# A change to a kernel

A Trainium2 kernel in raw Bass. Each change is traced through the code before it is run; then its result is given, and at the end why.

## The inputs

From the reference program:

~~~python
D_MODEL = 1024
BATCH = 1
SEQ = 512
DEPTH = 2
GLA_HEADS = 4
GLA_DK = D_MODEL // 2 // GLA_HEADS
GLA_DV = D_MODEL // GLA_HEADS
GLA_GATE_RANK = 16
GLA_TAU = 16.0
GLA_CHUNK = 64
SWA_HEADS = 16
SWA_KV_HEADS = 2
SWA_HD = 64
WINDOW = 128
SWA_BLOCK = 128
N_BUCKETS = 32
MAX_DISTANCE = 128
PEER_HEADS = 8
PEER_NKEYS = 128
PEER_NEXPERTS = PEER_NKEYS * PEER_NKEYS
PEER_QDIM = 256
PEER_TOPK = 16
PEER_TOKEN_BLOCK = 128
EPS = 1e-6
GLA_QK_W = GLA_HEADS * GLA_DK
GLA_V_W = GLA_HEADS * GLA_DV
SWA_Q_W = SWA_HEADS * SWA_HD
SWA_KV_W = SWA_KV_HEADS * SWA_HD
SPLIT_SIZES = (GLA_QK_W, GLA_QK_W, GLA_V_W, GLA_GATE_RANK, GLA_V_W, SWA_Q_W, SWA_KV_W, SWA_KV_W, D_MODEL, D_MODEL)
IN_W = GLA_QK_W * 2 + GLA_V_W * 2 + GLA_GATE_RANK + SWA_Q_W + SWA_KV_W * 2 + D_MODEL * 2
kernel_name = 'hybrid_gla_swa_peer_block'
_drawn_inputs = setup_inputs
def setup_inputs(seed: int = 0) -> dict:
    key = jax.random.key(seed)
    ks = jax.random.split(key, 21)
    f32 = jnp.float32
    nrm = lambda k, shape, s: jax.random.normal(k, shape, f32) * s
    L, D = DEPTH, D_MODEL
    return {
        'x': nrm(ks[0], (BATCH, SEQ, D), 1.0),
        'c': nrm(ks[1], (BATCH, D), 1.0),
        'w_ada': nrm(ks[2], (L, D, 6 * D), 0.5 * D ** -0.5),
        'b_ada': nrm(ks[3], (L, 6 * D), 0.02),
        'norm1_g': 1.0 + nrm(ks[4], (L, D), 0.02),
        'w_in': nrm(ks[5], (L, D, IN_W), D ** -0.5),
        'gla_gate_w2': nrm(ks[6], (L, GLA_GATE_RANK, GLA_QK_W), GLA_GATE_RANK ** -0.5),
        'gla_gate_b': nrm(ks[7], (L, GLA_QK_W), 0.1),
        'gla_norm_g': 1.0 + nrm(ks[8], (L, GLA_DV), 0.02),
        'swa_qnorm_g': 1.0 + nrm(ks[9], (L, SWA_HD), 0.02),
        'swa_knorm_g': 1.0 + nrm(ks[10], (L, SWA_HD), 0.02),
        'swa_sinks': nrm(ks[11], (L, SWA_HEADS), 0.5),
        'rel_bias': nrm(ks[12], (N_BUCKETS, SWA_HEADS), 0.2),
        'w_up_a': nrm(ks[13], (L, GLA_V_W, D), GLA_V_W ** -0.5),
        'w_up_b': nrm(ks[14], (L, SWA_Q_W, D), SWA_Q_W ** -0.5),
        'w_out': nrm(ks[15], (L, D, D), D ** -0.5),
        'norm2_g': 1.0 + nrm(ks[16], (L, D), 0.02),
        'peer_wq': nrm(ks[17], (L, D, PEER_HEADS * PEER_QDIM), D ** -0.5),
        'peer_subkeys': nrm(ks[18], (L, 2, PEER_NKEYS, PEER_QDIM // 2), (PEER_QDIM // 2) ** -0.5),
        'peer_u': nrm(ks[19], (L, PEER_NEXPERTS, D), D ** -0.5),
        'peer_v': nrm(ks[20], (L, PEER_NEXPERTS, D), 1.0),
    }
def setup_inputs(seed=0):
    import zlib
    import numpy as np
    out = dict(_drawn_inputs(seed))
    spreads = {}
    factors = {'gla_norm_g': 3.495, 'swa_qnorm_g': 7.51, 'swa_knorm_g': 6.515, 'swa_sinks': 53.692}
    for name, (base, spread) in spreads.items():
        noise = np.random.default_rng([zlib.crc32(name.encode()), seed]).standard_normal(out[name].shape)
        drawn = base * np.exp(spread * noise) if base else spread * noise
        out[name] = __import__('jax').numpy.asarray(drawn.astype(out[name].dtype))
    for name, factor in factors.items():
        out[name] = (out[name] * factor).astype(out[name].dtype)
    return out
~~~

## The kernel

This version passes the check below. Parts that the changes do not touch are left out, as marked.

~~~python
from contextlib import ExitStack
import numpy as np
import concourse.bass as bass
from concourse import mybir
ALU = mybir.AluOpType
ACT = mybir.ActivationFunctionType
F32 = mybir.dt.float32
F32R = mybir.dt.float32r
U32 = mybir.dt.uint32
AX_X = mybir.AxisListType.X
P = 128
DEPTH, SEQ, D = 2, 512, 1024
TT = SEQ // P
KC = D // P
GH, DK, DV, CHUNK = 4, 128, 256, 64
SH, HD = 16, 64
EPS = 1e-6
NEG = -1.0e30
LOWEST = -3.0e38
GLA_TAU = 16.0
PH, NK, TOPK = 8, 128, 16
PICKS = PH * TOPK
GT = 64
DT = TT - 1
DSEQ = DT * P
VB = 6
RING = 8
SPLITS = 4
HOT = 4
# ... lines 30 to 35 stand in the diff
U_Q, U_K, U_LR, U_V, U_R, U_SQ, U_SK, U_SV, U_MIXA, U_MIXB = 0, 4, 8, 9, 17, 25, 33, 35, 36, 52
U_OUT, U_WQ, U_U = 68, 76, 92
U_VE = U_U + NK
N_SPLIT = U_VE + NK
N_ADA1 = 2 * KC
N_ADA2 = N_ADA - N_ADA1
RAW = 4
ORDER_OF = []
for _l in range(DEPTH):
    _o = [("w", m) for m in range(U_MIXA + 4)]
    for _h in range(SH):
        _o += [("a", N_ADA1 + 2 * _h), ("a", N_ADA1 + 2 * _h + 1)] + ([("w", U_MIXA + 4 + _h)] if _h < 14 else [])
# ... lines 48 to 54 left out
PLACE = [{u: START[_l] + p for p, u in enumerate(ORDER_OF[_l])} for _l in range(DEPTH)]
SLOT = [{u: p - NK * _l for u, p in PLACE[_l].items()} for _l in range(DEPTH)]
COLUMN_UNITS = ([(m, "act") for m in range(U_Q, U_V)] + [(m, "act") for m in range(U_SQ, U_MIXA)]
                + [(m, "act" if m % 2 == 0 else "dve") for m in range(U_MIXA, U_OUT)]
                + [(m, "dve") for m in range(U_WQ, U_U)] + [(m, "act") for m in range(U_U, U_VE)])
ORDER = {m: n for n, (m, _) in enumerate(COLUMN_UNITS)}
# ... lines 61 to 65 left out
C_IDENT, C_IOTA, C_SCAN, C_CAUSAL, C_HEADS, C_ONES, N_CONST = 0, 128, 256, 768, 896, 1024, 1152
C_TOKEN = C_HEADS + 64
V_N1, V_N2, V_BADA, V_GB, V_QN, V_KN, N_COLS = 0, 8, 16, 64, 68, 69, 70
def constants():
# ... lines 70 to 73 left out
    c[:, C_SCAN:C_SCAN + SEQ] = (np.arange(SEQ) % CHUNK != 0)[None, :]
    same = i[:, None] // CHUNK == i[None, :] // CHUNK
    c[:, C_CAUSAL:C_CAUSAL + P] = same & (i[:, None] <= i[None, :])
    c[:, C_HEADS + 18] = (i < HD) / HD
    c[:, C_HEADS + 19] = (i >= HD) / HD
# ... lines 79 to 102 left out
class Chain:
    def __init__(self, eng, sem):
        self.eng, self.sem, self.n, self.off = eng, sem, 0, 0
    def __call__(self, ins):
        self.n += 1
        ins.then_inc(self.sem, 1)
# ... lines 109 to 115 left out
def trunk(nc, stream, x_in, c_in, cols_in, rows_in, w2_in, sub_in, rel_in, onehot_in, mask_in, const_in,
          out):
    band_d = nc.dram_tensor("band_bias", (SH, P * 384), F32, kind="Internal").ap()
    act_d = nc.dram_tensor("expert_act", (NK * P * SEQ, 1), F32, kind="Internal").ap()
# ... lines 120 to 123 left out
    def at(name, kb, shape, dt=F32):
        return nc.alloc_sbuf_tensor_at(name, shape, dt, offset=base + int(kb * 1024))
# ... lines 126 to 129 left out
    h_hi = at("h_hi", 48, [P, KC, SEQ], F32R)
    h_lo = at("h_lo", 64, [P, KC, SEQ], F32R)
    const = at("const", 80, [P, N_CONST])
    grow = at("grow", 84.5, [P, 2, D])
    cols = at("cols", 92.5, [P, DEPTH, N_COLS])
# ... lines 135 to 138 left out
    Z = 94.875
# ... lines 140 to 142 left out
    qT_s = at("qT_s", Z + 32, [P, 8, SEQ])
    kT_s = at("kT_s", Z + 48, [P, 2, SEQ])
    vT_s = at("vT_s", Z + 52, [P, SEQ])
    v_s = at("v_s", Z + 54, [P, TT, P])
    q_g = at("q_g", Z + 56, [P, GH, SEQ])
    k_g = at("k_g", Z + 64, [P, GH, SEQ])
    kinv = at("kinv", Z + 72, [P, GH, SEQ])
    ktail = at("ktail", Z + 80, [P, GH, TT, P])
    tmp = at("tmp", Z + 88, [P, 5, SEQ])
    attnT = at("attnT", Z + 98, [P, 2, GH, P])
    state = at("state", Z + 102, [P, 2, GH, DV])
    w2 = at("w2", Z + 102, [16, SEQ])
    lrT = at("lrT", Z + 110, [16, SEQ])
# ... lines 156 to 163 stand in the diff
    o_s = at("o_s", Z + 0, [P, TT, D])
    logit = at("logit", Z + 16, [P, 2, TT, 256])
    pT = at("pT", Z + 24, [P, 2, 8, P])
    bias_s = at("bias_s", Z + 88, [P, 4, 256])
    ob_hi = at("ob_hi", Z + 16, [P, KC, SEQ], F32R)
    ob_lo = at("ob_lo", Z + 32, [P, KC, SEQ], F32R)
    mixedT = at("mixedT", Z + 96, [P, KC, SEQ])
    sig_a = at("sig_a", 84.5, [P, 2, SEQ])
    sig = at("sig", Z + 0, [P, 4, SEQ])
    part = at("part", Z + 8, [P, 2, SEQ])
    diag = at("diag", Z + 48, [P, 16, P])
    xadd = at("xadd", Z + 56, [P, TT, SEQ])
    scores = at("scores", Z + 0, [P, TT, 16, P])
    gel = at("gel", Z + 32, [P, 2, SEQ])
    q_hi = at("q_hi", Z + 36, [P, 2, SEQ], F32R)
    q_lo = at("q_lo", Z + 40, [P, 2, SEQ], F32R)
# ... lines 180 to 231 left out
    ident = const[:, C_IDENT:C_IDENT + P]
    iota = const[:, C_IOTA:C_IOTA + P]
    with ExitStack() as ctx:
        ps = ctx.enter_context(nc.psum_tensor("ps", [P, 8, 512], F32))
# ... lines 236 to 250 left out
        x_ready, root_mm, spread_ready = sem("x_ready"), sem("root_mm"), sem("spread_ready")
# ... lines 252 to 258 left out
        sq_ready, sq_mm, sq_inv, sq_root, sqk_ready, vs_mm, vs_ready = (
            sem("sq_ready"), sem("sq_mm"), sem("sq_inv"), sem("sq_root"), sem("sqk_ready"), sem("vs_mm"), sem("vs_ready"))
# ... lines 261 to 294 left out
        def _(sp):
# ... lines 296 to 301 left out
            def load_down(l, n):
                if n < RAW:
                    sp.wait_ge(lo_ready, (l + 1) * U_VE - RAW + n + 1)
                elif n < RING:
# ... lines 306 to 309 left out
            def copy_down(l, n):
                unit = stream[N_ADA1 + PLACE[l]["w", U_VE] + n].rearrange("p (k c) -> p k c", k=2)
                g, dh, q = n // 8, n // 4 % 2, n % 4
                e = g * 1024 + q * 256
                sp.dma_start(down_d[l][e:e + 256, dh * 512:dh * 512 + 512].rearrange("(k p) c -> p k c", k=2), unit
                             ).then_inc(down_stored, 16)
            def load_listed(l, first, last):
                for p in range(first, last):
# ... lines 318 to 320 left out
                    elif p >= RAW:
# ... lines 322 to 330 left out
            for g in range(4):
                r = slice(32 * g, 32 * g + 32)
# ... lines 333 to 335 left out
            sp.dma_start(const[:], const_in).then_inc(consts_loaded, 16)
            sp.dma_start(cols[:], cols_in).then_inc(consts_loaded, 16)
# ... lines 338 to 346 left out
            for l in range(DEPTH):
# ... lines 348 to 354 left out
                swa = U_MIXA + 4
# ... lines 356 to 379 left out
                def load_pair(pair, b):
                    src = bass.ds(pair * 2, 2)
                    sp.dma_start(a_in[:, b], act_units[src, :, P:SEQ].rearrange("i j t -> j i t")
                                 ).then_inc(ag_loaded[b], 16)
                    sp.dma_start(g_in[:, b].rearrange("p c i t -> p c (i t)"),
                                 gate_d[:, :, src].rearrange("c j i t -> j c (i t)")).then_inc(ag_loaded[b], 16)
# ... lines 386 to 416 left out
        def _(act):
# ... lines 418 to 430 left out
                copy(w_hi[:, m, :], raw[:, slot % RAW, :]).then_inc(hi_ready, 1)
            def load_sqrt():
                act.activation(spare[:], const[:, C_ONES:C_ONES + 1], ACT.Sqrt)
            def split_down(l, n):
                act.wait_ge(down_loaded[n % RING], 16 * (l * (NK // RING) + n // RING + 1))
                act.wait_ge(unit_used, used(l, U_VE + n - SPLITS if n >= SPLITS else U_VE - 2 + min(n, 1)))
# ... lines 437 to 442 stand in the diff
                if m < U_K:
                    column_out(l, m, q_g[:, m - U_Q, :])
                elif m < U_LR:
                    column_out(l, m, k_g[:, m - U_K, :])
                elif m == U_LR:
                    column_out(l, m, lrT[:])
                elif m in (U_V + 3, U_V + 7):
                    dh = (m - U_V) // 4
                    copy(v_g[:, :, dh * 512:dh * 512 + 512], ps[:, 4:8, :]).then_inc(row_done, 1)
# ... lines 452 to 461 stand in the diff
                    c = (m - U_MIXA) // 2
                    if c >= 2:
                        act.wait_ge(col_dve, l * DVE_DONE + c - 1)
                    column_out(l, m, sig_a[:, c % 2, :], ACT.Sigmoid)
                elif m in range(U_MIXB, U_OUT, 2):
                    c = (m - U_MIXB) // 2
                    if c >= 2:
                        act.wait_ge(col_dve, l * DVE_DONE + 8 + c - 1)
                    column_out(l, m, sig[:, c % 4, :], ACT.Sigmoid)
            def norm(k):
                if k == 0:
                    act.wait_ge(x_loaded, 16)
                for tt in range(TT):
                    if k:
                        act.wait_ge(x_ready, (k - 1) * TT + tt + 1)
                    act.activation(ps[:, 2:4, :], x[:, tt, :].rearrange("p (a b) -> p a b", a=2), ACT.Square,
# ... lines 478 to 510 left out
            def transposed_hi(dst, count):
                for c in range(KC):
                    act.wait_ge(tr_mm, count + c + 1)
                    copy(dst[:, c, :], ps[:, 4 + c % 4, :]).then_inc(tr_hi, 1)
# ... lines 515 to 519 left out
            for l in range(DEPTH):
                norm(2 * l)
                for m in range(U_R):
                    after_unit(l, m)
                for h in range(GH):
                    k = l * GH + h
                    gb = cols[:, l, V_GB + h:V_GB + h + 1]
# ... lines 527 to 529 left out
                    step(act.activation(tmp[:, 0, :], ps[:, 2 + h % 2, :], ACT.Abs, bias=gb))
                    step(act.activation(tmp[:, 0, :], tmp[:, 0, :], ACT.Exp, scale=-1.0))
                    act.activation(tmp[:, 0, :], tmp[:, 0, :], ACT.Ln, bias=1.0).then_inc(soft, 1)
                    act.wait_ge(decay, k + 1)
                    act.activation(tmp[:, 2, :], tmp[:, 1, :], ACT.Exp, scale=1.0 / GLA_TAU)
                    act.activation(tmp[:, 3, :], tmp[:, 1, :], ACT.Exp, scale=-1.0 / GLA_TAU)
                    for c in range(8):
                        act.activation(tmp[:, 4, c * 64:c * 64 + 64], tmp[:, 1, c * 64:c * 64 + 64], ACT.Exp,
# ... lines 538 to 540 left out
                    after_unit(l, U_R + 2 * h)
                    after_unit(l, U_R + 2 * h + 1)
                    act.wait_ge(tail_mm, k + 1)
                    copy(ktail[:, h], ps[:, 0, :].rearrange("p (a b) -> p a b", a=TT)).then_inc(tail_ready, 1)
                for p in range(TT):
                    k = l * TT + p
                    for m in range(U_SQ + 3 * p, min(U_SQ + 3 * p + 3, U_MIXA)):
                        after_unit(l, m)
                    act.wait_ge(o_mm, k + 1)
                    for h in range(GH):
                        act.activation(tmp[:, h, 0:256], ps[:, 2 + h // 2, h % 2 * 256:h % 2 * 256 + 256],
# ... lines 552 to 569 stand in the diff
                    act.wait_ge(pT_mm, k + 1)
                    if h >= 2:
                        act.wait_ge(os_mm, k - 1)
                    copy(pT[:, h % 2], ps[:, 6:8, :].rearrange("p a (b c) -> p (a b) c", b=4)).then_inc(pT_ready, 1)
                act.wait_ge(c_loaded, 16 * (l + 2))
                act.activation(silu_row[:], silu_row[:], ACT.Silu).then_inc(silu_ready, 1)
                for h in range(SH):
# ... lines 577 to 585 left out
                    if h == 0:
                        after_unit(l, U_MIXA + 2)
                    if h <= 12:
                        after_unit(l, U_MIXA + 3 + h)
                keep_pT(SH - 1)
                transposed_hi(ob_hi, l * 2 * KC + KC)
                for m in range(U_MIXB, U_OUT):
                    after_unit(l, m)
# ... lines 594 to 596 left out
                for m in range(U_OUT, U_WQ):
                    if m == U_WQ - 2:
                        load_sqrt()
                    after_unit(l, m)
# ... lines 601 to 607 left out
                for m in range(U_WQ, U_U):
# ... lines 609 to 613 left out
                    copy(q_hi[:, n % 2, :], ps[:, ORDER[m] % 2, :]).then_inc(qhi_ready, 1)
# ... lines 615 to 617 left out
                def experts(i, n, first, extra=None):
                    for b in range(4):
                        mm = i * n + (U_U + first + b)
                        act.wait_ge(unit_used, used(l, mm))
                        if first + b + 2 < NK:
                            split_at(l, mm + 2, i * (n // RAW) + (SLOT[l]["w", U_U] + first + b + 2) // RAW, b % 2,
                                     (b + 2) % RAW)
                        else:
                            split_down(l, first + b + 2 - NK)
                        act.wait_ge(gel_stored[b % 2], i * (n * 8) + 16 * (l * NK + first + b - b % 2) // 2 + 16)
# ... lines 628 to 630 left out
                        act.wait_ge(col_act, i * n + (l * ACT_DONE + DONE[U_U][1] + first + b))
                        act.dma_start(act_units[bass.ds(i * n + (first + b), 1)].rearrange("o j t -> j (o t)"),
# ... lines 633 to 678 left out
                for n in range(NK):
# ... lines 680 to 682 left out
                    elif l < DEPTH - 1 and n < NK - 2:
# ... lines 684 to 724 left out
        def _(pe):
            def column_unit(m, bank, s, mov_hi, mov_lo, width=P, arriving=None, before=0):
                o = ps[0:width, bank, :]
                for c in range(KC):
                    if arriving:
                        pe.wait_ge(arriving, before + c + 1)
                    w = slice(c * P, c * P + width)
# ... lines 732 to 735 left out
            def row_unit(q, bank0, hi, lo, sta_hi, sta_lo, tiles=TT, opens=True, closes=True, by_tile=False):
# ... lines 737 to 739 left out
                for kk, tt in steps:
                    w = slice(kk * 512, kk * 512 + 512)
                    t = slice(tt * P, tt * P + P)
                    first, last = opens and q == 0 and kk == 0, closes and q == 3 and kk == 1
                    o = ps[:, bank0 + tt, :]
                    pe.matmul(o, sta_hi[:, 2 * q + kk, t], hi[:, w], start=first, stop=False)
                    pe.matmul(o, sta_hi[:, 2 * q + kk, t], lo[:, w], start=False, stop=False)
                    mm = pe.matmul(o, sta_lo[:, 2 * q + kk, t], hi[:, w], start=False, stop=last)
# ... lines 748 to 750 left out
            def column(l, m, mov_hi, mov_lo, width=P, arriving=None, before=0):
                pe.wait_ge(lo_ready, l * U_VE + m + 1)
                n = ORDER[m]
# ... lines 754 to 760 left out
            def unit(l, m):
                if m in ORDER:
                    mov, ready = (h_hi, h_lo), {}
                    if m == U_Q:
                        ready = dict(arriving=h_ready, before=2 * l * KC)
                    if m in range(U_MIXA + 1, U_MIXB, 2):
                        mov = (oa_hi, oa_lo)
                        if m == U_MIXA + 1:
                            ready = dict(arriving=tr_done, before=l * 2 * KC)
                    elif m in range(U_MIXB + 1, U_OUT, 2):
                        mov = (ob_hi, ob_lo)
                        if m == U_MIXB + 1:
                            ready = dict(arriving=tr_done, before=l * 2 * KC + KC)
                    column(l, m, *mov, width=16 if m == U_LR else P, **ready)
                else:
                    j, q = (m - U_V) // 4, (m - U_V) % 4
                    pe.wait_ge(lo_ready, l * U_VE + m + 1)
                    if q == 0 and j:
                        pe.wait_ge(row_done, l * 4 + j)
                    row_unit(q, 4, w_hi[:, m % 2, :], w_lo[:, m % 2, :], h_hi, h_lo)
            def norm(k):
                for c in range(KC):
# ... lines 783 to 786 left out
                    for tt in range(TT):
                        mm = pe.transpose(ps[:, 4 + c % 4, tt * P:(tt + 1) * P], xn[:, tt, c * P:(c + 1) * P], ident)
                    mm.then_inc(xT_mm, 1)
            def transposed(src, count):
                for c in range(KC):
                    if c >= 4:
                        pe.wait_ge(tr_done, count + c - 3)
                    for tt in range(TT):
                        mm = pe.transpose(ps[:, 4 + c % 4, tt * P:(tt + 1) * P], src[:, tt, c * P:(c + 1) * P], ident)
# ... lines 796 to 799 left out
            for h in range(SH):
                if h >= len(BAND_BANKS):
                    pe.wait_ge(band_out, h - len(BAND_BANKS) + 1)
                r = slice(32 * (h % 4), 32 * (h % 4) + 32)
                pe.matmul(ps[:, BAND_BANKS[h % len(BAND_BANKS)], 0:384], rel[r, h:h + 1].to_broadcast([32, P]), onehot[r],
                          start=True, stop=True).then_inc(band_mm, 1)
            for l in range(DEPTH):
                norm(2 * l)
                for m in range(U_R):
                    unit(l, m)
# ... lines 810 to 817 left out
                for h in range(GH):
# ... lines 819 to 821 left out
                    unit(l, U_R + 2 * h)
                    unit(l, U_R + 2 * h + 1)
# ... lines 824 to 826 left out
                    for p in range(TT):
                        mm = pe.transpose(ps[:, 0, p * P:(p + 1) * P], k_g[:, h, p * P:(p + 1) * P], ident)
                    mm.then_inc(tail_mm, 1)
                pe.wait_ge(row_done, l * 4 + 4)
                for p in range(TT):
# ... lines 832 to 840 left out
                    for e in range(2):
                        c = 2 * p + e
                        if e:
                            unit(l, U_SQ + 3 * p)
                        if c == 7:
                            break
                        if c:
                            pe.wait_ge(state_ready, l * 7 + c)
                        r = slice(64 * e, 64 * e + 64)
                        for h in range(GH):
                            mm = pe.matmul(ps[:, 4 + h // 2, h % 2 * 256:h % 2 * 256 + 256], ktail[r, h, p, :],
                                           v_g[r, p, h * DV:(h + 1) * DV], start=True, stop=True)
# ... lines 853 to 858 stand in the diff
                        pe.wait_ge(o_done, k)
                    for h in range(GH):
                        o = ps[:, 2 + h // 2, h % 2 * 256:h % 2 * 256 + 256]
                        t0 = p * P
                        pe.matmul(o, attnT[:, p % 2, h, :], v_g[:, p, h * DV:(h + 1) * DV], start=True, stop=False,
                                  skip_group_check=True)
                        if p:
                            pe.matmul(o[0:64], q_g[:, h, t0:t0 + 64], state[:, 0, h, :], start=False, stop=False,
                                      skip_group_check=True)
                        mm = pe.matmul(o[64:128], q_g[:, h, t0 + 64:t0 + 128], state[:, 1, h, :], start=False, stop=True,
                                       skip_group_check=True)
                    mm.then_inc(o_mm, 1)
# ... lines 871 to 881 stand in the diff
                unit(l, U_MIXA + 1)
# ... lines 883 to 894 stand in the diff
                    r = slice(HD * (h % 2), HD * (h % 2) + HD)
                    kv = h // 8
                    for b in range(TT):
                        o = ps[:, 4 + b // 2, b % 2 * 256:b % 2 * 256 + 256]
                        q = qT_s[r, h // 2, b * P:(b + 1) * P]
                        if b == 0:
                            mm = pe.matmul(o[:, 128:256], q, kT_s[r, kv, 0:P], start=True, stop=True)
                        else:
                            mm = pe.matmul(o, q, kT_s[r, kv, (b - 1) * P:(b + 1) * P], start=True, stop=True)
                    mm.then_inc(logit_mm, 1)
                def probs(h):
# ... lines 906 to 908 left out
                    for j in range(1, 8):
                        mm = pe.transpose(ps[:, 6 + j // 4, j % 4 * P:j % 4 * P + P],
                                          logit[:, h % 2, j // 2, j % 2 * P:j % 2 * P + P], ident)
                    mm.then_inc(pT_mm, 1)
                def values(h):
                    pe.wait_ge(pT_ready, l * SH + h + 1)
                    if h:
                        pe.wait_ge(os_ready, l * SH + h)
                    kv = slice(h // 8 * HD, h // 8 * HD + HD)
                    for b in range(TT):
                        o = ps[:, 3, b * HD:b * HD + HD]
                        if b:
# ... lines 921 to 929 stand in the diff
                    probs(h)
                    if h < 12:
                        unit(l, U_MIXA + 4 + h)
                    if h:
                        values(h - 1)
                unit(l, U_MIXB)
# ... lines 936 to 938 left out
                for m in range(U_MIXB + 1, U_OUT):
                    unit(l, m)
                    if m == U_MIXB + 1:
                        pe.wait_ge(diag_ready, l + 1)
                        for j in range(16):
                            mm = pe.matmul(ps[:, 4 + j // 4, j % 4 * P:j % 4 * P + P], const[:, C_ONES:C_ONES + P],
                                           diag[:, j, :], start=True, stop=True)
                        mm.then_inc(grow_mm, 1)
                for m in range(U_OUT, U_WQ):
# ... lines 948 to 951 left out
                    elif q == 0:
# ... lines 953 to 955 left out
                def score(n):
# ... lines 957 to 961 left out
                    k = slice(n % 2 * P, n % 2 * P + P)
                    for tt in range(TT):
                        t = slice(tt * P, tt * P + P)
# ... lines 965 to 974 left out
                def experts(i, n, first, extra=None):
                    for b in range(4):
                        e = i * n + (first + b)
# ... lines 978 to 984 left out
                for tt in range(1, TT):
# ... lines 986 to 989 left out
                    for r in range(3):
                        mm = pe.transpose(ps[:, 4, r * P:(r + 1) * P], picked[:, r, :], ident)
# ... lines 992 to 1025 left out
        def _(dve):
            step = Chain(dve, dve_step)
            tt_op = dve.tensor_tensor
            def settle(ins):
                step(ins)
                dve.sem_inc(fence, 1)
            def norm(k, before_scale=None):
                scale0, shift0 = (8, 0) if k % 2 == 0 else (32, 24)
                dve.wait_ge(sumsq, (k + 1) * TT)
                step(dve.tensor_scalar(small[:, 4:8], small[:, 0:4], 1.0 / D, EPS, ALU.mult, ALU.add))
                dve.reciprocal(small[:, 4:8], small[:, 4:8]).then_inc(meansq, 1)
                dve.wait_ge(rstd, k + 1)
                for tt in (0, 1, 3):
                    dve.tensor_scalar(xn[:, tt, :], x[:, tt, :], small[:, 4 + tt:5 + tt], None, ALU.mult
# ... lines 1040 to 1042 left out
                for c in range(0, KC + 2, 2):
                    if c < KC:
# ... lines 1045 to 1047 left out
                        dve.tensor_scalar(hf[:, c % 4, :], ps[:, 4 + c % 4, :], mod[:, scale0 + c:scale0 + c + 1],
                                          mod[:, shift0 + c:shift0 + c + 1], ALU.mult, ALU.add).then_inc(hf_ready, 1)
# ... lines 1050 to 1061 left out
            for h in range(SH):
                dve.wait_ge(band_mm, h + 1)
                tt_op(band[:, h, :], ps[:, BAND_BANKS[h % len(BAND_BANKS)], 0:384], mask_s[:], ALU.add).then_inc(band_out, 1)
            def modulation_unit(w, row, n):
                dve.tensor_tensor_reduce(w, w, row[:], 1.0, 0.0, ALU.mult, ALU.add, accum_out=mod[:, n:n + 1]
# ... lines 1067 to 1078 left out
            def modulation(l, first, count, ready):
                dve.wait_ge(ada_used, ready)
                w = slice(first, first + count)
                step(tt_op(mod[:, w], mod[:, w], cols[:, l, V_BADA + first:V_BADA + first + count], ALU.add))
                a, v = (8, V_N1) if first == 0 else (32, V_N2)
                step(dve.scalar_tensor_tensor(out=mod[:, a:a + 8], in0=mod[:, a:a + 8], scalar=1.0,
                                              in1=cols[:, l, v:v + 8], op0=ALU.add, op1=ALU.mult))
            def decay_of(l, h):
                k = l * GH + h
                dve.wait_ge(soft, k + 1)
                step(dve.tensor_scalar(tmp[:, 1, :], ps[:, 2 + h % 2, :], cols[:, l, V_GB + h:V_GB + h + 1], 0.0,
                                       ALU.add, ALU.min))
                step(tt_op(tmp[:, 2, :], tmp[:, 1, :], tmp[:, 0, :], ALU.subtract))
                step(dve.tensor_tensor_scan(tmp[:, 1, :], const[:, C_SCAN:C_SCAN + SEQ], tmp[:, 2, :], 0.0,
                                            ALU.mult, ALU.add))
                dve.tensor_scalar(small[:, 8 + h * 8:16 + h * 8], tmp[:, 1, CHUNK - 1:SEQ:CHUNK], 1.0 / GLA_TAU, None,
                                  ALU.mult).then_inc(decay, 1)
                dve.wait_ge(decay_exp, k + 1)
                dve.scalar_tensor_tensor(out=q_g[:, h, :], in0=q_g[:, h, :], scalar=DK ** -0.5, in1=tmp[:, 2, :],
                                         op0=ALU.mult, op1=ALU.mult)
                tt_op(kinv[:, h, :], k_g[:, h, :], tmp[:, 3, :], ALU.mult)
                tt_op(k_g[:, h, :], k_g[:, h, :], tmp[:, 4, :], ALU.mult).then_inc(keys_ready, 1)
                dve.wait_ge(keys_ready, k + 1)
            def gated_a(l, c):
                m = U_MIXA + 2 * c + 1
                dve.wait_ge(unit_used, used(l, m))
                dve.wait_ge(col_act, l * ACT_DONE + DONE[m - 1][1])
                tt_op(mixedT[:, c, :], ps[:, ORDER[m] % 2, :], sig_a[:, c % 2, :], ALU.mult).then_inc(col_dve, 1)
            for l in range(DEPTH):
                dve.tensor_scalar(cols[:, l, V_QN:V_QN + 1], cols[:, l, V_QN:V_QN + 1], HD ** -0.5, None, ALU.mult)
# ... lines 1109 to 1114 left out
                step(tt_op(r16, r16, rows[:, 0:DV].unsqueeze(1).to_broadcast([P, 16, DV]), ALU.mult))
                step(dve.memset(attnT[:], 0.0))
                mask = const[:, C_CAUSAL:C_CAUSAL + P].bitcast(U32).unsqueeze(1).to_broadcast([P, GH, P])
                def update(c):
# ... lines 1119 to 1121 left out
                    elif c > 1:
                        dve.wait_ge(o_mm, l * TT + (c + 1) // 2)
                    for h in range(GH):
                        u = ps[:, 4 + h // 2, h % 2 * 256:h % 2 * 256 + 256]
                        new = state[:, (c + 1) % 2, h, :]
                        if c == 0:
                            ins = dve.tensor_copy(new, u)
                        else:
                            ins = dve.scalar_tensor_tensor(out=new, in0=state[:, c % 2, h, :],
                                                           scalar=small[:, 40 + h * 8 + c:41 + h * 8 + c], in1=u,
                                                           op0=ALU.mult, op1=ALU.add)
                    ins.then_inc(state_ready, 1)
                    dve.wait_ge(state_ready, l * 7 + c + 1)
                for p in range(TT):
                    k = l * TT + p
                    dve.wait_ge(attn_mm, k + 1)
                    if p >= 2:
                        dve.wait_ge(o_mm, k - 1)
                    dve.copy_predicated(attnT[:, p % 2], mask, ps[:, 6, :].rearrange("p (a b) -> p a b", a=GH)
                                        ).then_inc(attn_ready, 1)
                    update(2 * p)
                    dve.wait_ge(o_sq, l * 16 + 4 * (p + 1))
                    if p:
                        dve.wait_ge(o_done, k)
                    step(dve.tensor_scalar(small[:, 76:80], small[:, 72:76], 1.0 / DV, EPS, ALU.mult, ALU.add))
                    dve.reciprocal(small[:, 76:80], small[:, 76:80]).then_inc(o_ms, 1)
                    if p < TT - 1:
                        update(2 * p + 1)
                    dve.wait_ge(o_rstd, k + 1)
                    for h in range(GH):
                        r = r_g[:, p, h * DV:(h + 1) * DV]
# ... lines 1153 to 1175 stand in the diff
                    dve.wait_ge(prob_ready, l * SH + h + 1)
                    step(tt_op(den, den, small[:, w + 8:w + 12], ALU.add))
                    step(dve.reciprocal(den, den))
                    dve.wait_ge(os_mm, l * SH + h + 1)
                    tt_op(o_s[:, :, h * HD:(h + 1) * HD], ps[:, 3, 0:256].rearrange("p (a b) -> p a b", a=TT),
                          den.unsqueeze(2).to_broadcast([P, TT, HD]), ALU.mult).then_inc(os_ready, 1)
                for h in range(SH):
# ... lines 1183 to 1189 left out
                    tt_op(logit[:, s, 0, P:2 * P], lp[:, 0, P:2 * P], bias_s[:, h % 4, P:2 * P], ALU.add)
                    step(tt_op(logit[:, s, 1:4, :], lp[:, 1:4, :], bias_s[:, h % 4, :].unsqueeze(1).to_broadcast([P, 3, 256]),
                               ALU.add))
                    if h < SH - 4:
                        dve.sem_inc(bias_free, 1)
                    mx = small[:, 80 + 12 * (h % 4):84 + 12 * (h % 4)]
# ... lines 1196 to 1201 stand in the diff
                    if h in range(0, 13, 2):
                        gated_a(l, h // 2 + 1)
                    if h >= 2:
                        finish(h - 2)
                finish(SH - 2)
                finish(SH - 1)
                transposed_lo(ob_lo, ob_hi, l * 2 * KC + KC)
                modulation(l, N_ADA1, N_ADA2, ada_count(l, N_ADA - 1))
                for j in range(16):
                    g = (16 if j < 8 else 40) + j % 8
                    ins = dve.tensor_scalar(diag[:, j, :], ident, mod[:, g:g + 1], None, ALU.mult)
                ins.then_inc(diag_ready, 1)
                for c in range(KC):
# ... lines 1215 to 1219 left out
                    tt_op(part[:, c % 2, :], ps[:, ORDER[m] % 2, :], sig[:, c % 4, :], ALU.mult).then_inc(col_dve, 1)
                    dve.wait_ge(col_dve, l * DVE_DONE + DONE[m][1])
                    tt_op(mixedT[:, c, :], mixedT[:, c, :], part[:, c % 2, :], ALU.add).then_inc(mixed_sum, 1)
# ... lines 1223 to 1231 left out
                for m in range(U_OUT, U_WQ):
                    if (m - U_OUT) % 4 == 3:
                        dh = (m - U_OUT) // 4
                        w = slice(dh * 512, dh * 512 + 512)
                        if dh == 0:
                            dve.wait_ge(unit_used, used(l, m))
                            tt_op(xadd[:], ps[:, 4:8, :], grow[:, 0, w].unsqueeze(1).to_broadcast([P, TT, 512]),
                                  ALU.mult).then_inc(row_dve, 1)
                            dve.wait_ge(row_dve, l + 1)
                            step(tt_op(x[:, :, w], x[:, :, w], xadd[:], ALU.add))
                        else:
                            for tt in range(TT):
# ... lines 1244 to 1247 left out
                                step(tt_op(xadd[:, tt, :], ps[:, 4 + tt, :], grow[:, 0, w], ALU.mult))
                                tt_op(x[:, tt, w], x[:, tt, w], xadd[:, tt, :], ALU.add).then_inc(x_ready, 1)
# ... lines 1250 to 1255 left out
                def top16(vals, rest_v, tops, idx, count):
                    for j in range(count):
                        ins = dve.max(tops(j)[:, 0:8], vals(j))
                    settle(ins)
                    for j in range(count):
                        ins = dve.match_replace(rest_v(j), tops(j)[:, 0:8], vals(j), LOWEST)
                    settle(ins)
                    for j in range(count):
                        ins = dve.max(tops(j)[:, 8:16], rest_v(j))
                        dve.max_index(idx(j)[:, 0:8], tops(j)[:, 0:8], vals(j))
                    settle(ins)
                    for j in range(count):
                        ins = dve.max_index(idx(j)[:, 8:16], tops(j)[:, 8:16], rest_v(j))
                    settle(ins)
# ... lines 1270 to 1276 left out
                for m in range(U_WQ, U_U):
                    n = m - U_WQ
                    dve.wait_ge(qhi_ready, l * 16 + n + 1)
                    tt_op(q_lo[:, n % 2, :], ps[:, ORDER[m] % 2, :], q_hi[:, n % 2, :].bitcast(F32), ALU.subtract
# ... lines 1281 to 1286 left out
                def experts_of(h):
                    for tt in range(TT):
                        ins = tt_op(cand[:, tt, :].rearrange("p (a b) -> p a b", a=TOPK),
                                    top[:, tt, 2 * h, :].unsqueeze(2).to_broadcast([P, TOPK, TOPK]),
                                    top[:, tt, 2 * h + 1, :].unsqueeze(1).to_broadcast([P, TOPK, TOPK]), ALU.add)
                    settle(ins)
# ... lines 1293 to 1301 left out
                iota16 = const[:, C_IOTA:C_IOTA + TOPK].unsqueeze(1).to_broadcast([P, PICKS, TOPK])
                def pick_tile(tt):
# ... lines 1304 to 1307 left out
                    tt_op(best_t, best_t, gden_t[:, 8:16].unsqueeze(2).to_broadcast([P, PH, TOPK]), ALU.subtract
# ... lines 1309 to 1311 left out
                    for side in range(2):
                        src = posi_t.rearrange("p h k -> p (h k)")
                        if side == 0:
                            step(dve.tensor_scalar(half_it[:], src, 4, None, ALU.logical_shift_right))
                        else:
                            step(dve.tensor_scalar(half_it[:], src, 15, None, ALU.bitwise_and))
                        step(dve.tensor_copy(half_ft[:], half_it[:]))
                        step(tt_op(match_t[:], iota16, half_ft[:].unsqueeze(2).to_broadcast([P, PICKS, TOPK]),
# ... lines 1320 to 1322 left out
                        step(tt_op(m4, m4, t4.unsqueeze(2).to_broadcast([P, PH, TOPK, TOPK]), ALU.mult))
                        if tt > 1 and side == 0:
                            dve.wait_ge(pick_mm, l * DT + tt - 1)
                        step(dve.tensor_reduce(picked_t[:, side, :], match_t[:], AX_X, ALU.add))
                    if tt == 0:
                        step(dve.scalar_tensor_tensor(out=e_id[:], in0=picked_t[:, 0, :], scalar=float(NK),
                                                      in1=picked_t[:, 1, :], op0=ALU.mult, op1=ALU.add))
                        dve.tensor_copy(e_row[:], e_id[:])
                        step(dve.tensor_scalar(e_act[:], e_id[:], float(SEQ), const[:, C_TOKEN:C_TOKEN + 1],
                                               ALU.mult, ALU.add))
# ... lines 1333 to 1336 left out
                    step(dve.tensor_reduce(gden_t[:, 0:8], best_t, AX_X, ALU.add))
                    step(dve.reciprocal(gden_t[:, 0:8], gden_t[:, 0:8]))
                    share = gden_t[:, 0:8].unsqueeze(2).to_broadcast([P, PH, TOPK])
                    if tt == 0:
                        step(tt_op(gate0[:].rearrange("p (h k) -> p h k", h=PH), best_t, share, ALU.mult))
                    else:
                        tt_op(picked_t[:, 2, :].rearrange("p (h k) -> p h k", h=PH), best_t, share, ALU.mult
# ... lines 1344 to 1351 left out
                iota4 = iota.unsqueeze(1).to_broadcast([P, 4, P])
                with dve.Fori(0, DT) as tt:
                    step.enter(tt, 1)
                    step(dve.tensor_copy(pick[:], idxT[:, bass.ds(tt + 1, 1)].rearrange("p o a b -> p (o a) b")))
                    def row(n, r):
                        return pick[:, r, 4 * n:4 * n + 4].unsqueeze(2).to_broadcast([P, 4, P])
# ... lines 1358 to 1361 left out
                    def weigh(n):
                        dve.wait_ge(same_ready, tt * 32 + (l * DT * 32 + n + 1))
                        tt_op(hot_i[:, n % HOT], same_i[:, n % 2].unsqueeze(2).to_broadcast([P, 4, 2, P]),
                              pick[:, 2:4, 4 * n:4 * n + 4].rearrange("p a t -> p t a").unsqueeze(3).to_broadcast([P, 4, 2, P]),
                              ALU.mult).then_inc(hot_ready, 1)
                    def add_lower(n):
# ... lines 1368 to 1371 left out
                        tt_op(g4, both[:, 1:8:2, :].rearrange("p t i -> p i t"), g4, ALU.add).then_inc(gate_ready, 1)
# ... lines 1373 to 1386 left out
                def product(j):
# ... lines 1388 to 1390 left out
                    tt_op(a6, a6, g_in[:, b], ALU.mult).then_inc(w_prod, 1)
# ... lines 1392 to 1400 left out
                def add_row(k):
                    row, w, o = down[k % VB][:], gate0[:, k:k + 1], y0[:] if k % 2 else even
                    dve.wait_ge(down_got[k % VB], 16 * (l * len(range(k % VB, PICKS, VB)) + k // VB + 1))
                    if k < 2:
                        dve.tensor_scalar(o, row, w, None, ALU.mult).then_inc(row_added, 1)
                    else:
                        dve.wait_ge(row_added, l * PICKS + k - 1)
                        dve.scalar_tensor_tensor(out=o, in0=row, scalar=w, in1=o, op0=ALU.mult, op1=ALU.add
# ... lines 1409 to 1417 left out
                for n in range(NK):
# ... lines 1419 to 1422 left out
                    while rows_n < PICKS and row_unit_of(rows_n) <= n:
                        if rows_n % TOPK == 0:
                            h = slice(rows_n, rows_n + TOPK)
                            dve.wait_ge(acts_got[rows_n // TOPK], 16 * (l + 1) * TOPK)
                            step(tt_op(gate0[:, h], gate0[:, h], acts0[:, h], ALU.mult))
# ... lines 1428 to 1434 left out
                step(tt_op(y0[:], y0[:], even, ALU.add))
                step(tt_op(y0[:], y0[:], grow[:, 1, :], ALU.mult))
                dve.wait_ge(unit_used, used(l, U_VE + NK - 5))
                step(tt_op(ysum[:], ps[:, 2:5, :], grow[:, 1, 0:512].unsqueeze(1).to_broadcast([P, DT, 512]), ALU.mult))
                step(tt_op(x[:, 1:TT, 0:512], x[:, 1:TT, 0:512], ysum[:], ALU.add))
                tt_op(x[:, 0, :], x[:, 0, :], y0[:], ALU.add).then_inc(finished, 1)
                for tt in range(1, TT):
# ... lines 1442 to 1445 left out
                    step(tt_op(ysum[:, tt - 1, :], ps[:, 4 + tt, :], grow[:, 1, 512:], ALU.mult))
                    tt_op(x[:, tt, 512:], x[:, tt, 512:], ysum[:, tt - 1, :], ALU.add).then_inc(finished, 1)
# ... lines 1448 to 1450 left out
_INS = ["stream", "x", "c", "cols", "rows", "w2", "sub", "rel", "onehot", "mask", "const"]
def lay_out(x, c, w_ada, b_ada, norm1_g, w_in, gla_gate_w2, gla_gate_b, gla_norm_g, swa_qnorm_g, swa_knorm_g,
# ... lines 1453 to 1463 left out
    cols = np.empty((P, DEPTH, N_COLS), f)
# ... lines 1465 to 1467 left out
    at = np.cumsum([0, 512, 512, 1024, 16, 1024, 1024, 128, 128, 1024, 1024])
    for l in range(DEPTH):
        gq, gk, gv, lr, gr, sq, sk, sv, ga, gb = (w_in[l][:, at[j]:at[j + 1]] for j in range(10))
        lr = np.concatenate([lr, np.zeros((D, P - 16), f)], 1)
        sk2 = np.concatenate([sk[:, :HD], sk[:, :HD], sk[:, HD:], sk[:, HD:]], 1)
# ... lines 1473 to 1509 left out
~~~

## The check

Each version is built for the chip and then run in the instruction-level simulator with its race detector on. The run must end, and the outputs must be finite and agree with the reference within bounds. A version can fail by a data race, a semaphore race, a deadlock, NaN or inf, wrong values, a read of memory that it has not written, or a refusal by the build. The simulator fills memory that was never written with NaN and refuses most reads of bytes that still belong to an earlier tile. The race detector takes semaphore waits and drains, with what follows from them, as order. Queue order serves between TensorE's matmuls and transposes, except in the row-tile case below; on another engine it does not order a compute instruction's write after an earlier compute instruction's read, whatever the distance. It also counts as data races, when nothing orders them, two engines on one PSUM bank and 32-partition quadrant, reads included; two matmuls from different row tiles of one tiling mode into one bank and quadrant; and two Pool instructions in which different Q7 cores both read or both write the same 16 partitions, the cores being counted from each operand's start partition. A wait on an engine's compute instruction covers its earlier compute instructions. Most reads of SBUF or PSUM bytes last written under another tensor's name are refused, padding included.

## Change 1, to the kernel above

~~~diff
--- before.py
+++ after.py
@@ -30,6 +30,8 @@
 ROW0 = 7
 BAND_BANKS = (0, 1, 4, 5, 6, 7)
 PICK0 = 20
+ROOTS = (8, 9, 0, 1, 2, 3, 4, 5, 6, 7)
+ROOT_BANKS = (4, 5, 6, 7, 2, 3)
 HOT0 = PICK0 + 4 * DT
 HOT_UNITS = 80
 N_ADA = 6 * KC
@@ -156,8 +158,9 @@
     xn = at("xn", Z + 16, [P, TT, D])
     silu_first = at("silu_first", Z + 0, [P, D])
     silu_row = at("silu_row", Z + 92, [P, D])
-    inv_rms = at("inv_rms", Z + 92, [20, SEQ])
-    spread = at("spread", Z + 98, [20, 10 * P])
+    inv_rms = at("inv_rms", Z + 110, [P, SEQ])
+    spread = at("spread", Z + 104, [P, 3, P])
+    squares = [at(f"square{b}", Z + kb, [P, SEQ]) for b, kb in enumerate((64, 66, 68, 70, 96, 108.5))]
     hf = at("hf", Z + 88, [P, 4, SEQ])
     oa_hi = at("oa_hi", Z + 56, [P, KC, SEQ], F32R)
     oa_lo = at("oa_lo", Z + 72, [P, KC, SEQ], F32R)
@@ -437,6 +440,11 @@
                 copy(down_hi(n), down_raw(n)).then_inc(hi_ready, 1)
             def column_out(l, m, dst, func=ACT.Copy):
                 act.activation(dst, ps[0:dst.shape[0], ORDER[m] % 2, :], func).then_inc(col_act, 1)
+            def square(l, m):
+                t = m - U_SQ
+                if t >= 6:
+                    act.wait_ge(sq_mm, l * 10 + t - 5)
+                act.activation(squares[t % 6][:], ps[:, ORDER[m] % 2, :], ACT.Square).then_inc(sq_ready, 1)
             def after_unit(l, m):
                 act.wait_ge(unit_used, used(l, m))
                 split_next(l, m + 2)
@@ -452,10 +460,9 @@
                 elif m in (U_R + 3, U_R + 7):
                     dh = (m - U_R) // 4
                     act.activation(r_g[:, :, dh * 512:dh * 512 + 512], ps[:, 4:8, :], ACT.Silu).then_inc(row_done, 1)
-                elif m in range(U_SQ, U_SK):
-                    column_out(l, m, qT_s[:, m - U_SQ, :])
-                elif m in range(U_SK, U_SV):
-                    column_out(l, m, kT_s[:, m - U_SK, :])
+                elif m in range(U_SQ, U_SV):
+                    square(l, m)
+                    column_out(l, m, qT_s[:, m - U_SQ, :] if m < U_SK else kT_s[:, m - U_SK, :])
                 elif m == U_SV:
                     column_out(l, m, vT_s[:])
                 elif m in range(U_MIXA, U_MIXB, 2):
@@ -552,18 +559,11 @@
                                        ACT.Square, accum_out=small[:, 72 + h:73 + h]).then_inc(o_sq, 1)
                     act.wait_ge(o_ms, k + 1)
                     act.activation(small[:, 76:80], small[:, 76:80], ACT.Sqrt).then_inc(o_rstd, 1)
-                transposed_hi(oa_hi, l * 2 * KC)
-                def square(t):
-                    src = qT_s[:, t, :] if t < 8 else kT_s[:, t - 8, :]
-                    if t >= 2:
-                        act.wait_ge(sq_mm, l * 10 + t - 1)
-                    act.activation(tmp[:, t % 2, :], src, ACT.Square).then_inc(sq_ready, 1)
-                square(0)
-                for t in range(1, 10):
-                    square(t)
-                after_unit(l, U_MIXA)
                 act.wait_ge(sq_inv, l + 1)
                 act.activation(inv_rms[:], inv_rms[:], ACT.Sqrt).then_inc(sq_root, 1)
+                act.wait_ge(sq_mm, (l + 1) * 10)
+                transposed_hi(oa_hi, l * 2 * KC)
+                after_unit(l, U_MIXA)
                 after_unit(l, U_MIXA + 1)
                 def keep_pT(h):
                     k = l * SH + h
@@ -853,6 +853,11 @@
                         mm.then_inc(upd_mm, 1)
                     for m in range(U_SQ + 3 * p + 1, min(U_SQ + 3 * p + 3, U_MIXA)):
                         unit(l, m)
+                    for t in range(max(4 * p - 4, 0), min(4 * p, 10)):
+                        pe.wait_ge(sq_ready, l * 10 + t + 1)
+                        r, w = 32 * (t % 4), C_HEADS + 18 - 2 * (t // 4)
+                        pe.matmul(ps[r:r + 32, 7, :], const[:, w:w + 32], squares[t % 6][:], start=t < 4, stop=t >= 6,
+                                  skip_group_check=True).then_inc(sq_mm, 1)
                     pe.wait_ge(attn_ready, k + 1)
                     pe.wait_ge(state_ready, l * 7 + 2 * p + 1)
                     if p:
@@ -871,11 +876,6 @@
                 unit(l, U_MIXA)
                 pe.wait_ge(o_done, (l + 1) * TT)
                 transposed(r_g, l * 2 * KC)
-                for t in range(10):
-                    pe.wait_ge(sq_ready, l * 10 + t + 1)
-                    w = C_HEADS + 18 - 2 * t
-                    pe.matmul(ps[0:20, 2, :], const[:, w:w + 20], tmp[:, t % 2, :], start=t == 0, stop=t == 9
-                              ).then_inc(sq_mm, 1)
                 for b in range(TT):
                     mm = pe.transpose(ps[:, 3, b * P:(b + 1) * P], vT_s[:, b * P:(b + 1) * P], ident)
                 mm.then_inc(vs_mm, 1)
@@ -883,12 +883,13 @@
                 pe.wait_ge(sq_root, l + 1)
                 pe.wait_ge(spread_ready, l + 1)
                 pe.wait_ge(vs_ready, l + 1)
-                for t in range(10):
-                    if t >= 2:
-                        pe.wait_ge(sqk_ready, l * 10 + t - 1)
-                    pe.matmul(ps[:, 2 + t % 2, :], spread[:, t * P:t * P + P], inv_rms[:], start=True, stop=True
-                              ).then_inc(root_mm, 1)
-                pe.wait_ge(sqk_ready, (l + 1) * 10)
+                def roots(first, last):
+                    for n in range(first, last):
+                        t = ROOTS[n]
+                        if n >= 6:
+                            pe.wait_ge(sqk_ready, l * 10 + n - 5)
+                        r = slice(32 * (t % 4), 32 * (t % 4) + 32)
+                        pe.matmul(ps[:, ROOT_BANKS[n % 6], :], spread[r, t // 4, :], inv_rms[r], start=True, stop=True).then_inc(root_mm, 1)
                 def logits(h):
                     if h:
                         pe.wait_ge(logit_ready, l * SH + h)
@@ -921,9 +922,14 @@
                             pe.matmul(o, pT[:, h % 2, 2 * b, :], v_s[:, b - 1, kv], start=True, stop=False)
                         mm = pe.matmul(o, pT[:, h % 2, 2 * b + 1, :], v_s[:, b, kv], start=b == 0, stop=True)
                     mm.then_inc(os_mm, 1)
+                roots(0, 4)
+                unit(l, U_MIXA + 2)
+                roots(4, 8)
+                pe.wait_ge(sqk_ready, l * 10 + 8)
                 logits(0)
-                unit(l, U_MIXA + 2)
                 unit(l, U_MIXA + 3)
+                roots(8, 10)
+                pe.wait_ge(sqk_ready, l * 10 + 10)
                 for h in range(SH):
                     if h < SH - 1:
                         logits(h + 1)
@@ -1153,23 +1159,29 @@
                         ins = dve.scalar_tensor_tensor(out=r, in0=ps[:, 2 + h // 2, h % 2 * 256:h % 2 * 256 + 256],
                                                        scalar=small[:, 76 + h:77 + h], in1=r, op0=ALU.mult, op1=ALU.mult)
                     ins.then_inc(o_done, 1)
+                dve.wait_ge(sq_mm, (l + 1) * 10)
+                step(dve.tensor_scalar(inv_rms[:], ps[:, 7, :], EPS, None, ALU.add))
+                dve.reciprocal(inv_rms[:], inv_rms[:]).then_inc(sq_inv, 1)
                 transposed_lo(oa_lo, oa_hi, l * 2 * KC)
-                dve.tensor_copy(spread[:].rearrange("k (a b) -> k a b", b=HD),
-                                ident[0:20, 0:20].unsqueeze(2).to_broadcast([20, 20, HD])).then_inc(spread_ready, 1)
+                for g in range(4):
+                    r = slice(32 * g, 32 * g + 32)
+                    ins = dve.tensor_copy(spread[r].rearrange("k r (a b) -> k (r a) b", b=HD),
+                                          ident[r, 32 * g:32 * g + 6].unsqueeze(2).to_broadcast([32, 6, HD]))
+                ins.then_inc(spread_ready, 1)
                 dve.wait_ge(vs_mm, l + 1)
                 dve.tensor_copy(v_s[:], ps[:, 3, :].rearrange("p (a b) -> p a b", a=TT)).then_inc(vs_ready, 1)
-                dve.wait_ge(sq_mm, (l + 1) * 10)
-                step(dve.tensor_scalar(inv_rms[:], ps[0:20, 2, :], EPS, None, ALU.add))
-                dve.reciprocal(inv_rms[:], inv_rms[:]).then_inc(sq_inv, 1)
-                for t in range(10):
-                    src = qT_s[:, t, :] if t < 8 else kT_s[:, t - 8, :]
-                    g = cols[:, l, V_QN:V_QN + 1] if t < 8 else cols[:, l, V_KN:V_KN + 1]
-                    dve.wait_ge(root_mm, l * 10 + t + 1)
-                    dve.scalar_tensor_tensor(out=src, in0=src, scalar=g, in1=ps[:, 2 + t % 2, :], op0=ALU.mult,
-                                             op1=ALU.mult).then_inc(sqk_ready, 1)
                 gated_a(l, 0)
-                dve.wait_ge(sqk_ready, (l + 1) * 10)
+                dve.wait_ge(sq_root, l + 1)
                 dve.sem_inc(bias_free, 1)
+                def rooted(first, last):
+                    for n in range(first, last):
+                        t = ROOTS[n]
+                        src = qT_s[:, t, :] if t < 8 else kT_s[:, t - 8, :]
+                        g = cols[:, l, V_QN:V_QN + 1] if t < 8 else cols[:, l, V_KN:V_KN + 1]
+                        dve.wait_ge(root_mm, l * 10 + n + 1)
+                        dve.scalar_tensor_tensor(out=src, in0=src, scalar=g, in1=ps[:, ROOT_BANKS[n % 6], :], op0=ALU.mult,
+                                                 op1=ALU.mult).then_inc(sqk_ready, 1)
+                rooted(0, 8)
                 def finish(h):
                     w = 80 + 12 * (h % 4)
                     den = small[:, w + 4:w + 8]
@@ -1196,6 +1208,7 @@
                     step(dve.tensor_reduce(mx, logit[:, s], AX_X, ALU.max))
                     dve.tensor_scalar(mx, mx, rows[:, DV + h:DV + h + 1], -1.0, ALU.max, ALU.mult).then_inc(logit_ready, 1)
                     if h == 0:
+                        rooted(8, 10)
                         dve.wait_ge(silu_ready, l + 2)
                     streamed_modulation(l, N_ADA1 + 2 * h)
                     streamed_modulation(l, N_ADA1 + 2 * h + 1)
~~~

### Trace

1. The diff, in order.
- Constants: `ROOTS` and `ROOT_BANKS` (banks 4, 5, 6, 7, 2, 3).
- SBUF: `inv_rms` becomes [128, 512] at Z+110. `spread` becomes [128, 3, 128] at Z+104. Six `squares` of 2 KiB sit at Z+64, 66, 68, 70, 96 and 108.5.
- ACT: `square(l, m)` reads PSUM bank `ORDER[m] % 2` in `after_unit`, and increments `sq_ready`. The old square loop goes. The `sq_inv` and `sq_mm` waits now precede `transposed_hi`.
- PE: the square sums move into the p loop, bank 7, four quadrants. The ten roots are split around `U_MIXA + 2` and `U_MIXA + 3`.
- DVE: `inv_rms` is read from bank 7 before `transposed_lo`. `spread` is built in four quadrants. `rooted` is split 8 + 2.

2. Square sums, arithmetic. p=1 issues t=0..3, p=2 issues t=4..7, p=3 issues t=8, 9. The column windows start at `C_HEADS` + 18, 16 and 14, so columns 18 and 19 land on rows 0/1, 2/3 and 4/5 of quadrant t % 4. `start=t < 4` opens each quadrant once. The Trainium skill's PSUM page makes the zero region bank × written quadrants, so the four openings do not clear each other. Stops fall on t=6, 7 (quadrants 2, 3) and t=8, 9 (quadrants 0, 1). Each group closes.

3. Could these sums block? At p=1 PE needs `sq_ready` 4, from units 25..28. PE has issued 25 to 30 by then, and ACT handles 25..27 at p=0 and 28 at the head of p=1, before its `o_mm` wait for p=1. At p=3, t=9 is unit 34, issued before the sums; ACT handles it before its `o_mm` wait. For t=6, ACT needs `sq_mm` 1, supplied at PE's p=1. No cycle appears here.

4. First four squares against `k_g`. `k_g` is Z+64..72. Its last printed reader is the tail transpose, and ACT performs `act.wait_ge(tail_mm, k + 1)` for every head before the p loop. These four locations are free. `square4` at Z+96 is `tmp[:, 4]`; the `o_sq` activations use only `tmp[:, 0..3]`, and the DVE reader of `tmp[:, 4]` ends with `keys_ready`, upstream of the tail. This one is free too.

5. `square5` at Z+108.5. Its span is Z+108.5 to Z+110.5. `state` is `at("state", Z + 102, [P, 2, GH, DV])`, 2 × 4 × 256 × 4 = 8192 bytes, so it runs from Z+102 to Z+110. Slot 1 is Z+106..110, head 2 is 108..109 and head 3 is 109..110. `square5` therefore covers half of head 2 and all of head 3 of `state[:, 1]`. Is `state` dead when t=5 is written?

6. t=5 is unit 30. ACT handles it at p=1, in `range(U_SQ + 3, U_SQ + 6)`, before `act.wait_ge(o_mm, k + 1)` for p=1. Its waits are `unit_used` for unit 30 and none on `sq_mm`, since t < 6. DVE's `update(2)` has put a live value into `state[:, (2 + 1) % 2]`, slot 1; PE's `state_ready` wait of 3 before the c=3 work, ahead of unit 30, orders that write earlier. But PE's p=1 output matmul reads `state[:, 1, h, :]` after unit 30, and `update(3)` reads `state[:, c % 2, h, :]`, slot 1. Does anything hold ACT back until those reads? Its printed path between unit 30 and the Square has only `unit_used` and the weight split, and neither needs a later `o_mm` or `state_ready`. Nothing printed closes this: ACT's write is unordered with PE's reads.

7. If ACT wins, PE also reads bytes last written under the name `square5`, and the values are destroyed. If PE wins, it is still an unordered write after read. t=5 is rewritten at no other trip, and this occurs in both layers. Slot 1 is also rewritten by `update(4)` over a square that PE consumes at p=2. PE waits `state_ready` 5 before those sums, so the matmul for t=5 would read a state value.

8. Bank 7 afterwards. DVE reads `ps[:, 7, :]` into `inv_rms` after its last `o_done`. PE then runs `unit(l, U_MIXA)`, `pe.wait_ge(o_done, (l + 1) * TT)` and `transposed(r_g, ...)`. For c=3 the transposes write bank `4 + 3`, bank 7, and only c >= 4 waits on `tr_done`. The `sq_inv` wait sits on ACT, which delays the copy out but not PE's write. Does `unit(l, U_MIXA)` carry the order? Its weights are split at unit 34, before this read, so no printed wait gives it. PE's write and DVE's read of bank 7 are unordered: a second race, with both engines on one bank and quadrant.

9. Roots. `spread[r]` and `inv_rms[r]` both start at 32·(t % 4), K=32, so each root is a row tile writing one full bank. n=0..5 use distinct banks, and n >= 6 waits `sqk_ready` for the earlier user of that bank. Different row tiles in one bank are thus separated by the DVE read. Within `spread`, partition 32g + 2·(t // 4) + e selects head half e, matching the rows of step 2.

10. Other neighbours. `rooted(8, 10)` runs after the h = 0 logits and before heads 14 and 15, and `ROOTS` places t = 6, 7 last, which only heads 12..15 need. The `logits(0)` guard `sqk_ready` 8 covers K and q tile 0. `inv_rms` at Z+110..112 overlaps the tail of `square5`, but DVE writes it after `sq_mm` 10.

11. Ranking. The `square5` overlap is met first, at p=1 of layer 0: ACT's write against PE's reads of `state[:, 1]`, with no ordering line. The bank 7 conflict follows after p=3. A refusal for a foreign name, or wrong values, could surface from the same overlap, but the unordered access holds on every schedule. A data race is the forecast.

Verdict before the run: it fails with a data race (chance of passing: 4 in 100).

### Result

The version failed with a data race.

~~~text
RaceCondition: Single-core race (core 0)
READ(state_75) without proper synchronization with prior op WRITE(square5_88) which is Activation instruction #141, but this READ is only synchronized with Activation instructions through #136.
Prior Instruction I-2360 : ACT Activation out=[dt.float32@square5_88_set:[[512, 128], [1, 512]]] in=[dt.float32@ps_set:[[4096, 128], [1, 512]], 0, 1, 0] func=ActivationFunctionType.Square  update:S[sq_ready]++1
Current Instruction I-10669 :  PE Matmult out=[dt.float32@ps_set+263680:[[4096, 64], [1, 256]]] in=[dt.float32@state_75_set+1536:[[2048, 128], [1, 256]], dt.float32@q_g_69_set+1216:[[2048, 128], [1, 64]]] start_tensor_calc=False stop_tensor_calc=True tile_size=(128, 64) tile_position=(0, 64) 
~~~

## Trying a fix

Steps 5 to 7 found it: `square5_88` is ACT's #141, and PE's read at `state_75_set+1536` is slot 1, head 2, with `q_g` at p=1. Five buffers suffice, which removes the overlap. Step 8's bank 7 slip needs PE to wait on `sq_inv`.

~~~diff
--- before.py
+++ after.py
@@ -161,5 +161,5 @@
     inv_rms = at("inv_rms", Z + 110, [P, SEQ])
     spread = at("spread", Z + 104, [P, 3, P])
-    squares = [at(f"square{b}", Z + kb, [P, SEQ]) for b, kb in enumerate((64, 66, 68, 70, 96, 108.5))]
+    squares = [at(f"square{b}", Z + kb, [P, SEQ]) for b, kb in enumerate((64, 66, 68, 70, 96))]
     hf = at("hf", Z + 88, [P, 4, SEQ])
     oa_hi = at("oa_hi", Z + 56, [P, KC, SEQ], F32R)
@@ -443,7 +443,7 @@
             def square(l, m):
                 t = m - U_SQ
-                if t >= 6:
-                    act.wait_ge(sq_mm, l * 10 + t - 5)
-                act.activation(squares[t % 6][:], ps[:, ORDER[m] % 2, :], ACT.Square).then_inc(sq_ready, 1)
+                if t >= 5:
+                    act.wait_ge(sq_mm, l * 10 + t - 4)
+                act.activation(squares[t % 5][:], ps[:, ORDER[m] % 2, :], ACT.Square).then_inc(sq_ready, 1)
             def after_unit(l, m):
                 act.wait_ge(unit_used, used(l, m))
@@ -857,5 +857,5 @@
                         pe.wait_ge(sq_ready, l * 10 + t + 1)
                         r, w = 32 * (t % 4), C_HEADS + 18 - 2 * (t // 4)
-                        pe.matmul(ps[r:r + 32, 7, :], const[:, w:w + 32], squares[t % 6][:], start=t < 4, stop=t >= 6,
+                        pe.matmul(ps[r:r + 32, 7, :], const[:, w:w + 32], squares[t % 5][:], start=t < 4, stop=t >= 6,
                                   skip_group_check=True).then_inc(sq_mm, 1)
                     pe.wait_ge(attn_ready, k + 1)
@@ -876,4 +876,5 @@
                 unit(l, U_MIXA)
                 pe.wait_ge(o_done, (l + 1) * TT)
+                pe.wait_ge(sq_inv, l + 1)
                 transposed(r_g, l * 2 * KC)
                 for b in range(TT):
~~~

No square touches `state` now. The new wait at t=5 needs `sq_mm` 1 from PE's p=1 sums, which need only `sq_ready` 4; t=9 needs `sq_mm` 5 from p=2, which needs `sq_ready` 8. Neither closes a cycle. `sq_inv` orders DVE's read of bank 7 before the transposes and depends on sums already issued. A hidden fault in the later roots, or in a left-out line, is the remaining risk. Chance of passing: 77 in 100.

The patched version passed the check.

The pass shows neither the reported race nor a deadlock. Dropping `square5` removes that race; the `sq_inv` wait serves step 8's bank 7, and the run does not isolate that hunk, and the patched version was not run on a chip. The patch cures the fault. It gives up one buffer of run-ahead: ACT's t = 5 now waits for PE's first sum. All 32 transposes of `r_g`, four for each of the eight values of c, now wait for `sq_inv`, though the bank 7 hazard begins at c = 3. The fix text's count for t = 9 is too high: PE's sum for t = 4 raises `sq_mm` to 5 and needs only `sq_ready` 5; 8 is what all of the p = 2 sums need.

## Why change 1 failed

The deciding rule, that only waits and drains, with what follows from them, order one engine's write against another engine's reads, comes from the check. Before the change, the squares went into `tmp[:, t % 2]` after the p loop, clear of `state`, with an `sq_mm` wait from t = 2.

A chip would be harmed. The bytes are shared and the Trainium skill's page "Trainium Architecture — The Big Picture" calls unsynchronised concurrent access a real hazard. Apart from timing, `update(4)` rewrites slot 1 before PE sums t = 5, so that sum reads state values (not run).

The trace in hindsight. The forecast was right. Step 6 decided it, on step 5's overlap. The message confirms the PE pair; DVE's reads in `update(3)` and the later overwrite in step 7 were not run. Step 8's second fault, bank 7, was not seen in a run either, and it rested partly on left-out split lines. The patched version orders that pair with PE's `sq_inv` wait. Step 6 also passed over the left-out body of the weight split.

To carry over. When a change places a scratch buffer at an offset chosen by hand, add up the byte span of each tensor near it. Where they overlap, check which order puts each write of the buffer after the last read of the old value, and each later write of the other tensor after the buffer's last read.
